# Transformer trunk with gated recurrence, sink attention and gated feed-forward layers

A Trainium2 kernel in Tile, and a series of changes to it. Each change is traced through the code, then its result is given.

The kernel carries six 128-row blocks of width 1024, 512 tokens of one sequence and 256 of another, through recurrent, attention and gated feed-forward layers. In the projections and feed-forward layers each float32 operand is split into a rounded part and a remainder, and three matmuls form each product. Most feed-forward tiles use seven block products, `p1` to `p7`, in place of eight: sums of weight blocks are formed while weights are staged, and differences of activations by `mix` or `sums`. `take`, `release` and `ahead` keep the staged weights within eight `w` buffers, and products accumulate in the eight PSUM banks of the `ps` tag. Tile orders every access through its dependencies, while the list `deferred` lets normalisation transposes and `sums` run between matmuls.

## The inputs

The reference program's inputs, by name, type and shape:

~~~text
x_prompt: float32 [1, 512, 1024]
x_sample: float32 [1, 256, 1024]
norm_g: float32 [2, 3, 1024]
final_norm_g: float32 [1024]
ffn_w1: float32 [2, 2, 1024, 5632]
ffn_w2: float32 [2, 2, 2816, 1024]
hg_w_in: float32 [1, 1024, 5120]
hg_w_o: float32 [1, 1024, 1024]
hg_g_norm: float32 [1, 1024]
hg_lb: float32 [2, 2, 1024]
sw_w_qkv: float32 [1, 1024, 1536]
sw_w_o: float32 [1, 1024, 1024]
sw_sinks: float32 [1, 16]
na_w_qkv: float32 [0, 1024, 3072]
na_w_o: float32 [0, 1024, 1024]
na_rpb: float32 [0, 16, 15, 31]
~~~

## The kernel

This version passes the check below. Parts that the changes do not touch are left out, as marked.

~~~python
import itertools
import math
from contextlib import ExitStack, nullcontext
import concourse.bass as bass
import concourse.tile as tile
from concourse import mybir
from concourse._compat import with_exitstack
F32 = mybir.dt.float32
F32R = mybir.dt.float32r
U8 = mybir.dt.uint8
AF = mybir.ActivationFunctionType
ALU = mybir.AluOpType
AX = mybir.AxisListType
P = 128
D = 1024
DFF = 2816
NC = D // P
NF = DFF // P
TA, TB = 512, 256
T = TA + TB
NBLK = T // P
EPS = 1e-6
HEADS = 8
LEVELS = 7
KV = 4
GQ = 4
HD = 64
RD = 16
NEG = -3.0e38
SEQS = ((0, TA), (TA, TB))
H = T // 2
HB = H // P
PLAIN = 2
GROUPS = (NF - PLAIN) // 4
WBUFS = 8
RAWBUFS = 4
SLOTS = 21
RING = 1024
PACKED = 1
UP = ("p1", "p7", "p2", "p5", "p4", "p6", "p3")
TOK = ("p1", "p2", "p7", "p6", "p5", "p4", "p3")
TCHAIN = {"p2": "p1", "p4": "p5", "p3": "p7"}
OUT = ("p1", "p2", "p3", "p7", "p6", "p4", "p5")
LEAD = ((0, 0), (0, 3), (0, 4), (1, 0))
DOWN = ("p1", "p2", "p5", "p4", "p7", "p6", "p3")
FACTOR = {"p1": "b00", "p2": "b10", "p3": "b11", "p4": "t4", "p5": "t1", "p6": "t2", "p7": "t3"}
class Trunk:
    def __init__(self, ctx, tc, consts):
        self.tc, self.nc = tc, tc.nc
        pool = lambda name, **kw: ctx.enter_context(tc.tile_pool(name=name, bufs=1, **kw))
        self.cp = pool("consts")
        self.xp = pool("xp")
        self.wp = pool("wp")
        self.tp = pool("tp")
        self.sp = pool("stats")
        self.ap = pool("arena")
        self.pp = pool("psum", space=bass.MemoryType.PSUM)
        self.dp = pool("dram", space=bass.MemoryType.DRAM)
        self.uid = 0
        self.deferred = []
        self.queue, self.loaded, self.staged, self.held = [], [], {}, 0
        self.setup(consts)
    def name(self, s):
        self.uid += 1
        return f"{s}_{self.uid}"
    def ps(self, n=512):
        t = self.pp.tile([P, 512], F32, tag="ps", name=self.name("ps"), bufs=8)
        return t[:, :n]
    def tmp(self, n, dt=F32):
        tag, bufs, size = ("tA", 8, TA) if n > TB else ("tB", 2, TB)
        t = self.tp.tile([P, size], dt, tag=tag, name=self.name(tag), bufs=bufs)
        return t[:, :n]
    def big(self, shape, dt=F32):
        return self.ap.tile(shape, dt, tag="big", name=self.name("big"), bufs=SLOTS)
    def stat(self, n, bufs=16):
        t = self.sp.tile([P, 8], F32, tag="stat", name=self.name("stat"), bufs=bufs)
        return t[:, :n]
    def xt(self):
        return self.xp.tile([P, D], F32, tag="x", name=self.name("x"), bufs=NBLK)
    def pairs(self, tiles):
        return [[(t[:, 0, lo : lo + n], t[:, 1, lo : lo + n]) for t in tiles] for lo, n in SEQS]
    def setup(self, consts):
        nc, cp = self.nc, self.cp
        self.consts = consts
        ident, rows = consts[0], consts[4]
        self.eps = cp.tile([P, 1], F32, name="eps")
        nc.vector.memset(self.eps, EPS)
        warm = self.stat(1)
        nc.scalar.activation(warm, self.eps, AF.Sqrt)
        raw = self.tmp(P)
        nc.scalar.dma_start(raw, ident)
        self.identr = cp.tile([P, P], F32R, name="ident_r")
        nc.vector.tensor_copy(self.identr, raw)
        self.ident = self.identr.bitcast(F32)
        n = sum(r.shape[0] for r in rows)
        cols = self.tmp(P)
        lo = 0
        for r in rows:
            nc.scalar.dma_start(cols[lo : lo + r.shape[0], :], r)
            lo += r.shape[0]
        pt = self.ps(n)
        nc.tensor.transpose(pt, cols[:n, :], self.ident[:n, :n])
        self.cols = cp.tile([P, n], F32, name="cols")
        nc.vector.tensor_copy(self.cols, pt)
    def load_tables(self):
        nc, cp = self.nc, self.cp
        sinks = self.consts[5]
        self.nsinks = cp.tile([P, KV * GQ], F32, name="nsinks")
        nc.scalar.dma_start(self.nsinks, sinks.partition_broadcast(P))
        nc.gpsimd.tensor_scalar(self.nsinks, self.nsinks, -1.0, 1.0, ALU.mult, ALU.mult)
    def load_masks(self):
        raw = self.big([P, LEVELS + 1, P])
        self.masks = self.tp.tile([P, LEVELS + 1, P], U8, tag="tB", name=self.name("masks"), bufs=2)
        self.nc.scalar.dma_start(raw, self.consts[1])
        self.nc.gpsimd.tensor_copy(self.masks, raw)
    def load_bands(self):
        t = self.big([P, 8 * RD + 3 * P])
        self.rope = t[:, : 8 * RD].rearrange("p (b i d) -> p b i d", i=2, d=RD)
        self.nc.scalar.dma_start(self.rope, self.consts[2])
        self.band = t[:, 8 * RD :]
        self.nc.scalar.dma_start(self.band, self.consts[3])
    def plan(self, key, src, shape):
        self.queue.append((key, (src,), shape, None))
    def plan_quad(self, key, srcs, shape, order):
        self.queue.append((key, srcs, shape, order))
    def into(self, out, src):
        self.nc.gpsimd.dma_start(out, src, accum_op=ALU.add)
    def load_next(self):
        key, srcs, shape, how = self.queue.pop(0)
        if how in (TOK, OUT):
            self.loaded.append((len(srcs), self.tok_steps(key, srcs, how)))
            return
        raws = []
        for src in srcs:
            t = self.wp.tile([P, 1024], F32, tag="wr", name=self.name("wr"), bufs=RAWBUFS)
            raw = t[:, : shape[0] * shape[1]].rearrange("p (a b) -> p a b", a=shape[0])
            if len(srcs) < 4:
                src = src.rearrange("(k p) c -> p k c", p=P)
            self.last_load = self.nc.sync.dma_start(raw, src)
            raws.append(raw)
        if len(raws) == 1:
            steps = self.plain_steps(key, raws[0], shape)
        else:
            steps = self.quad_steps(key, raws, srcs, how)
        self.loaded.append((len(raws), steps))
    def wtile(self):
        return self.wp.tile([P, 1024], F32R, tag="w", name=self.name("w"), bufs=WBUFS)
    def plain_steps(self, key, raw, shape):
        def go():
            n = shape[0] * shape[1]
            hi, lo = (self.wtile()[:, :n].rearrange("p (a b) -> p a b", a=shape[0]) for _ in range(2))
            self.nc.scalar.copy(hi, raw)
            self.nc.vector.tensor_sub(lo, raw, hi.bitcast(F32))
            self.staged[key] = (hi, lo, 2)
        return [(2, go)]
    def quad_steps(self, key, raws, srcs, order):
        nc = self.nc
        flat = lambda t: t.rearrange("p a b -> p (a b)")
        up = len(raws) == 2
        if up:
            a11, a12, a21, a22 = (flat(t[:, h : h + 4, :]) for t in raws for h in (0, 4))
            three = [srcs[1].rearrange("(k p) c -> p k c", p=P)[:, :4, :]]
# ... lines 163 to 166 left out
        for i, src in enumerate(three):
            t = self.wp.tile([P, 512], F32, tag="s3", name=self.name("s3"), bufs=2)
            self.last_load = nc.sync.dma_start(t.rearrange("p (a b) -> p a b", a=src.shape[1]), src)
            self.into(t, a11[:, i * 512 : (i + 1) * 512])
            s3.append(t)
        self.into(a21, a22)
        def split(name, srcs, eng=None):
            if up:
                w = self.wtile()
                hi, lo = w[:, :512], w[:, 512:]
            else:
                hi, lo = self.wtile(), self.wtile()
            n = srcs[0].shape[-1]
            for i, src in enumerate(srcs):
                h, l = (t[:, i * n : (i + 1) * n] for t in (hi, lo))
                nc.scalar.copy(h, src)
                (eng or nc.vector).tensor_sub(l, src, h.bitcast(F32))
            view = lambda t: t.rearrange("p (a b) -> p a b", a=4 if up else 2)
            self.staged[(*key, name)] = (view(hi), view(lo), 1 if up else 2)
        own = {"p1": [a11], "p2": [a12], "p3": [a12], "p4": [a22], "p5": [a21], "p6": [a11], "p7": s3}
        pin = self.tc.keep_in_program_order
        add = {"second": lambda: nc.vector.tensor_add(a11, a11, a21), "fourth": lambda: nc.vector.tensor_add(a12, a12, a11)}
        before = {} if up else {"p6": "second", "p3": "fourth"}
        behind = {"p5": "second", "p4": "fourth"} if up else {}
        def step(name):
            if name in before:
                pin(add[before[name]]())
            split(name, own[name], nc.gpsimd if up and name == "p5" else None)
            if name in behind:
                pin(add[behind[name]]())
        return [(1 if up else 2, lambda name=name: step(name)) for name in order]
    def tok_steps(self, key, srcs, order):
        nc = self.nc
        flat = lambda t: t.rearrange("p a b -> p (a b)")
        def fetch(src):
            t = self.wp.tile([P, 1024], F32, tag="wr", name=self.name("wr"), bufs=RAWBUFS)
            nc.sync.dma_start(t.rearrange("p (a b) -> p a b", a=2), src[0])
            parts = [[t], [self.tmp(512), self.tmp(512)]]
            for a, t in enumerate(parts[1]):
                self.last_load = nc.sync.dma_start(t, src[1][:, a, :])
            return parts
# ... lines 208 to 210 left out
        s3 = [
            [self.wp.tile([P, 512], F32, tag="s3", name=self.name("s3"), bufs=2) for _ in range(2)],
            [more[:, a, :] for a in range(2)],
        ]
        for kp in range(2):
            for a, t in enumerate(s3[kp]):
                self.last_load = nc.sync.dma_start(t, srcs[2][kp][:, a, :])
                self.into(t, a11[0][0][:, a * 512 : (a + 1) * 512] if kp == 0 else a11[1][a])
            for t, u in zip(a21[kp], a22[kp]):
                self.into(t, u)
        own = {"p1": a11, "p2": a12, "p3": a12, "p4": a22, "p5": a21, "p6": a11, "p7": s3}
        behind = {"p1": (a11, a21), "p2": (a12, a11)}
        def step(name, kp):
            hi, lo = self.wtile(), self.wtile()
            at = 0
            for src in own[name][kp]:
                n = src.shape[-1]
                h, l = (t[:, at : at + n] for t in (hi, lo))
                self.split(src, h, l)
                at += n
            view = lambda t: t.rearrange("p (a b) -> p a b", a=2)
            self.staged[(*key, name, kp)] = (view(hi), view(lo), 2)
            if name in behind:
                for t, u in zip(*(parts[kp] for parts in behind[name])):
                    self.into(t, u)
        return [(2, lambda name=name, kp=kp: step(name, kp)) for name in order for kp in range(2)]
    def stage_next(self):
        if not self.loaded:
            self.load_next()
        steps = self.loaded[0][1]
        n, go = steps.pop(0)
        go()
        self.held += n
        if not steps:
            self.loaded.pop(0)
        inuse = lambda e: e[0] if len(e[1]) > 4 or e[0] < 4 else 0
        while self.queue and sum(inuse(e) for e in self.loaded) + len(self.queue[0][1]) <= RAWBUFS:
            self.load_next()
    def take(self, key):
        while key not in self.staged:
            self.stage_next()
        return self.staged[key][:2]
    def release(self, key):
        self.held -= self.staged.pop(key)[2]
    def done(self, key):
        self.release(key)
        self.ahead()
    def ahead(self):
        while self.queue or self.loaded:
            if not self.loaded:
                self.load_next()
            if self.held + self.loaded[0][1][0][0] > WBUFS:
                return
            self.stage_next()
    def later(self, *steps):
        self.deferred += steps
    def run_later(self, n=1):
        for _ in range(min(n, len(self.deferred))):
            self.deferred.pop(0)()
    def mm3(self, out, a, b, first, last):
        nc = self.nc
        nc.tensor.matmul(out, a[0], b[0], start=first, stop=False)
        nc.tensor.matmul(out, a[0], b[1], start=False, stop=False)
        nc.tensor.matmul(out, a[1], b[0], start=False, stop=last)
    def split(self, src, hi, lo):
        self.nc.scalar.copy(hi, src)
        self.nc.vector.tensor_sub(lo, src, hi.bitcast(F32))
    def load_x(self, srcs):
        nc = self.nc
        self.x = [None] * NBLK
        last = None
        blocks = [srcs[s][lo : lo + P, :] for s, (_, n) in enumerate(SEQS) for lo in range(0, n, P)]
# ... lines 283 to 296 left out
        self.turn(0, 1, 0, True)
        with self.tc.issue_after(order):
            self.stage_next()
            self.stage_next()
        self.load_tables()
        def rest():
            for b in range(HB, NBLK):
                self.norm_block(b)
            for part in range(2):
                for kp in range(2):
                    self.block(part, 0, 0)
                    o = self.ops[(f"b{part}0", kp)].bitcast(F32)
                    nc.vector.tensor_add(self.tn[(part, 0)][:, kp], o[:, :, 0, :], o[:, :, 1, :])
        self.later(rest, lambda: self.turn(1, 0, 0), lambda: self.turn(1, 1, 0), self.sums)
    def norm_block(self, b, vector=False):
        nc = self.nc
        xn, r = self.big([P, D]), self.stat(1)
        if vector:
            nc.vector.tensor_tensor_reduce(xn, self.x[b], self.x[b], 1.0, 0.0, ALU.mult, ALU.add, r)
        else:
            nc.scalar.activation(xn, self.x[b], AF.Square, accum_out=r)
        last = nc.scalar.activation(r, r, AF.Sqrt, bias=self.eps, scale=1.0 / D).ins
        nc.vector.reciprocal(r, r)
        nc.vector.tensor_scalar(xn, self.x[b], r, None, ALU.mult)
        self.xn[b] = xn
        return last
    def turn(self, half, part, row, first=False):
        nc = self.nc
        feeds_ffn = row != 4
        if half == 0 and part == 0:
            if feeds_ffn:
                self.h = None
                self.ops = {}
                self.tn = {}
            else:
                self.h = [self.big([P, 2, T], F32R) for _ in range(NC)]
        for m in range(4 * part, 4 * part + 4):
            pt = self.ps(H)
            for i in range(HB):
                src = self.xn[HB * half + i][:, m * P : (m + 1) * P]
                nc.tensor.transpose(pt[:, i * P : (i + 1) * P], src, self.ident)
            g = self.cols[:, row * NC + m : row * NC + m + 1]
            if first:
                name, kp = f"b{part}{half}", m % 4 // 2
                if (name, kp) not in self.ops:
                    self.ops[(name, kp)] = self.big([P, 2, 2, H], F32R)
                hi, lo = self.operand(name, m % 4)
                nc.scalar.activation(hi, pt, AF.Copy, scale=g)
                nc.vector.scalar_tensor_tensor(lo, pt, g, hi.bitcast(F32), ALU.mult, ALU.subtract)
                continue
            if feeds_ffn:
                nc.scalar.activation(self.block(part, half, m % 4), pt, AF.Copy, scale=g)
                continue
            hi, lo = (self.h[m][:, i, half * H : (half + 1) * H] for i in range(2))
            nc.scalar.activation(hi, pt, AF.Copy, scale=g)
            nc.vector.scalar_tensor_tensor(lo, pt, g, hi.bitcast(F32), ALU.mult, ALU.subtract)
        if feeds_ffn and not first:
            for kp in range(2):
                self.put(f"b{part}{half}", kp, self.tn[(part, half)][:, kp])
    def block(self, part, half, k):
        if (part, half) not in self.tn:
            self.tn[(part, half)] = self.big([P, 2, 2, H])
        return self.tn[(part, half)][:, k // 2, k % 2, :]
    def put(self, name, kp, src, ops=None):
        if ops is None:
            ops = self.ops
        t = ops[(name, kp)] = self.big([P, 2, 2, H], F32R)
        self.split(src, t[:, :, 0, :], t[:, :, 1, :])
    def operand(self, name, k, ops=None):
        t = (ops or self.ops)[(name, k // 2)]
        return t[:, k % 2, 0, :], t[:, k % 2, 1, :]
    def mix(self, b11, b12, b21, b22, put, early=False):
        sub = self.nc.vector.tensor_sub
        sub(b22, b12, b22)
        sub(b12, b11, b12)
        if early:
            put("t3", b22)
            sub(b11, b11, b22)
            put("t2", b11)
            sub(b21, b21, b11)
            put("t4", b21)
            put("t1", b12)
            return
        put("t1", b12)
        sub(b11, b11, b22)
        sub(b21, b21, b11)
        put("t4", b21)
        put("t3", b22)
        put("t2", b11)
    def sums(self):
        for kp in range(2):
            tiles = (self.tn[(i // 2, i % 2)][:, kp] for i in range(4))
            self.mix(*tiles, lambda name, src: self.put(name, kp, src))
    def spill_factors(self):
        self.kept = {}
        for name in ("t3", "t2", "t1", "t4"):
            for kp in range(2):
                t = self.kept[(name, kp)] = self.dp.tile([P, 4 * H], F32, name=self.name("kept"))
                self.nc.gpsimd.dma_start(t, self.ops[(name, kp)].bitcast(F32).rearrange("p a b c -> p (a b c)"))
    def reload_factor(self, name):
        for kp in range(2):
            t = self.ops[(name, kp)] = self.big([P, 2, 2, H], F32R)
            self.nc.sync.dma_start(t.bitcast(F32).rearrange("p a b c -> p (a b c)"), self.kept[(name, kp)])
    xn = [None] * NBLK
    def after_block(self, b, row):
        if row is None:
            self.final_block(b)
            return
        self.norm_block(b)
        if b % HB < HB - 1:
            return
        half = b // HB
        self.later(lambda: self.turn(half, 0, row), lambda: self.turn(half, 1, row))
        if half and row != 4:
            self.later(self.sums)
    def plan_ffn(self, tag, w1, w2):
        def up(i):
            gate, up = (w1[:, c * P : (c + 1) * P] for c in (i, NF + i))
            if i < PLAIN:
                self.plan((tag, i, 0), gate, (NC, P))
                self.plan((tag, i, 1), up, (NC, P))
            else:
                self.plan_quad((tag, i), (gate, up), (NC, P), UP)
        for g in range(GROUPS):
            for i in range(4 * g, 4 * g + 4):
                up(i)
            rows = w2[4 * g * P : (4 * g + 4) * P, :].rearrange("(a k p) c -> k p a c", p=P, k=2)
            srcs = [rows[k][:, :, c * 512 : (c + 1) * 512] for c in range(2) for k in range(2)]
            self.plan_quad((tag, "down", g), srcs, (2, 512), DOWN)
        for i in range(NF - 2, NF):
            up(i)
        for c in range(2):
            self.plan((tag, "last", c), w2[(NF - 2) * P :, c * 512 : (c + 1) * 512], (2, 512))
    def up_plain(self, tag, j, half):
        pss = []
        for c in range(2):
            wh, wl = self.take((tag, j, c))
            ps = self.ps(H)
            for k in range(NC):
                b = self.operand(f"b{k // 4}{half}", k % 4)
                self.mm3(ps, (wh[:, k, :], wl[:, k, :]), b, k == 0, k == NC - 1)
                if half == 0 and k in (((), (2, 6)), ((3, 7), (3, 7)))[j][c]:
                    self.run_later()
            if half:
                self.done((tag, j, c))
            pss.append(ps)
        t = self.tmp(H)
        self.nc.scalar.activation(t, pss[0], AF.Silu)
        self.nc.vector.tensor_mul(t, t, pss[1])
        return t
    def product(self, key, name, src, ps, first, last):
        wh, wl = self.take((*key, name))
        for k in range(4):
            a, b = (wh[:, k, :], wl[:, k, :]), self.operand(src, k)
            for i, (x, y) in enumerate(((0, 0), (0, 1), (1, 0))):
                self.nc.tensor.matmul(
                    ps,
                    a[x],
                    b[y],
                    start=first and k == 0 and i == 0,
                    stop=k == 3 and i == 2,
                    skip_group_check=True,
                )
        self.release((*key, name))
    def up_pair(self, tag, j):
        nc = self.nc
        key = (tag, j)
        a, b, c, d = (self.ps(H) for _ in range(4))
        v, w, t = (self.tmp(H) for _ in range(3))
        p = lambda name, ps, first, last: self.product(key, name, FACTOR[name], ps, first, last)
        p("p1", a, True, False)
        nc.scalar.copy(v, a)
        self.ahead()
        p("p7", c, True, False)
        nc.scalar.copy(w, c)
        self.ahead()
        p("p2", a, False, True)
        nc.scalar.activation(a, a, AF.Silu)
        self.ahead()
        p("p5", d, True, False)
        nc.vector.tensor_sub(w, w, d)
        self.ahead()
        p("p4", c, False, True)
        p("p6", b, True, True)
        nc.vector.tensor_sub(v, v, b)
        nc.vector.tensor_sub(t, c, v)
        nc.vector.tensor_mul(t, t, a)
        yield t
        nc.vector.tensor_sub(w, w, v)
        self.ahead()
        p("p3", d, False, True)
        nc.vector.tensor_add(v, v, d)
        self.last_act = nc.scalar.activation(v, v, AF.Silu).ins
        self.last_dve = nc.vector.tensor_mul(w, v, w).ins
        yield w
        self.ahead()
    def down_quad(self, tag, g, hid):
        nc = self.nc
        cols = lambda b, c: self.x[b][:, c * 512 : (c + 1) * 512]
        if g == 0:
            for i in range(HB):
                x12, x21, x22 = cols(HB + i, 0), cols(i, 1), cols(HB + i, 1)
                nc.vector.tensor_add(x12, x12, x22)
                nc.vector.tensor_sub(x21, x21, x22)
        banks = {}
        for name in DOWN:
            wh, wl = self.take((tag, "down", g, name))
            chain = {"p2": "p1", "p4": "p5", "p3": "p7"}.get(name, name)
            for i in range(HB):
                if name == chain:
                    banks[(chain, i)] = self.ps()
                ps = banks[(chain, i)]
                sl = slice(i * P, (i + 1) * P)
                for kp in range(2):
                    h = hid[FACTOR[name]]
                    a, w = (h[:, kp, 0, sl], h[:, kp, 1, sl]), (wh[:, kp, :], wl[:, kp, :])
                    for q, (x, y) in enumerate(((0, 0), (0, 1), (1, 0))):
                        nc.tensor.matmul(
                            ps,
                            a[x],
                            w[y],
                            start=name == chain and kp == 0 and q == 0,
                            stop=kp == 1 and q == 2,
                            skip_group_check=True,
                        )
                x22 = cols(HB + i, 1)
                dst = {"p2": cols(i, 0), "p4": cols(i, 1), "p3": cols(HB + i, 0)}.get(name, x22)
                self.add_x(dst, ps, -0.5 if name in ("p1", "p5") else 0.5)
            self.done((tag, "down", g, name))
        if g == GROUPS - 1:
            for i in range(HB):
                x12, x21, x22 = cols(HB + i, 0), cols(i, 1), cols(HB + i, 1)
                nc.vector.tensor_sub(x12, x12, x22)
                nc.vector.tensor_add(x21, x21, x22)
    def add_x(self, x, ps, c):
        if c == 1.0:
            self.nc.vector.tensor_add(x, ps, x)
        else:
            self.nc.vector.scalar_tensor_tensor(x, ps, c, x, ALU.mult, ALU.add)
    def ffn(self, tag, next_row):
        for g in range(GROUPS):
            hid = {}
            def put(name, src, kp):
                if name not in hid:
                    hid[name] = self.big([P, 2, 2, H], F32R)
                self.split(src, hid[name][:, kp, 0, :], hid[name][:, kp, 1, :])
            def gather(ts, kp):
                self.mix(ts[0], ts[1], ts[2], ts[3], lambda name, src: put(name, src, kp))
            if g == 0:
                ts = {}
                for half in range(2):
                    for j in range(PLAIN):
                        t = ts[2 * j + half] = self.up_plain(tag, j, half)
                        name = f"b{j}{half}"
                        if name != "b01":
                            put(name, t, 0)
                gather(ts, 0)
                self.run_later(len(self.deferred))
            for kp in range(2):
                if g == 0 and kp == 0:
                    continue
                ts = []
                for j in range(2):
                    for half, t in enumerate(self.up_pair(tag, 4 * g + 2 * kp + j)):
                        ts.append(t)
                        name = f"b{j}{half}"
                        if name != "b01":
                            put(name, t, kp)
                gather(ts, kp)
            self.down_quad(tag, g, hid)
        hids = []
        for j in range(NF - 2, NF):
            hid = self.big([P, 2, T], F32R)
            for half, t in enumerate(self.up_pair(tag, j)):
                self.split(t, *(hid[:, i, half * H : (half + 1) * H] for i in range(2)))
            hids.append(hid)
        if next_row is None:
            self.load_final()
        banks = {}
        def add(b, k, hid):
            sl = slice(b * P, (b + 1) * P)
            for c in range(2):
                wh, wl = self.take((tag, "last", c))
                if k == 0:
                    banks[(b, c)] = self.ps()
                w = wh[:, k, :], wl[:, k, :]
                self.mm3(banks[(b, c)], (hid[:, 0, sl], hid[:, 1, sl]), w, k == 0, k == 1)
                if b == NBLK - 1 and k:
                    self.done((tag, "last", c))
        for b in range(NBLK):
            for i, k in (((0, 0), (1, 0), (0, 1)), ((1, 1),))[b] if b < 2 else ((b, 0), (b, 1)):
                add(i, k, hids[k])
            for c in range(2):
                self.add_x(self.x[b][:, c * 512 : (c + 1) * 512], banks[(b, c)], 0.5)
            self.after_block(b, next_row)
            if b >= 4:
                self.run_later()
    def spill_x(self):
        self.spill = self.dp.tile([NBLK, P, D], F32, name=self.name("spill"))
        for b in range(NBLK):
            self.nc.scalar.dma_start(self.spill[b], self.x[b])
        self.x = [None] * NBLK
    def reload_x(self, blocks=range(NBLK)):
        for b in blocks:
            self.x[b] = self.xt()
            self.nc.scalar.dma_start(self.x[b], self.spill[b])
    def plan_tok(self, tag, w, c0):
        for i in range(4):
            self.plan((tag, i), w[i * 256 : (i + 1) * 256, c0 : c0 + 512], (2, 512))
    def proj_tok(self, tag, evac):
        rest = None
        for gb in range(NBLK):
            s, b = (0, gb) if gb < 4 else (1, gb - 4)
            ps = self.ps()
            sl = slice(gb * P, (gb + 1) * P)
            for k in range(NC):
                key = (tag, k // 2)
                wh, wl = self.take(key)
# ... lines 615 to 617 left out
                else:
                    lo = gb % HB * P
                    a = tuple(t[:, lo : lo + P] for t in self.operand(f"b{k // 4}{gb // HB}", k % 4))
                self.mm3(ps, a, c, k == 0, k == NC - 1)
                if k == 5:
                    self.run_later()
                if k % 2:
                    if gb == NBLK - 1:
                        self.done(key)
                    if k < NC - 1:
                        yield
            if rest:
                rest()
            rest = evac(s, b, ps)
            if rest and gb == NBLK - 1:
                self.later(rest)
            yield
    @staticmethod
    def weave(main, feed, pieces, steps=LEVELS + 1, also=None):
        used = 0
        for i, _ in enumerate(main):
            if also:
                also(i)
            while used * steps < (i + 1) * pieces:
                used += 1
                next(feed, None)
    @staticmethod
    def drain(it):
        for _ in it:
            pass
    def lower_bounds(self, row0):
        nc = self.nc
        a = self.cols[:, row0 : row0 + 32].rearrange("p (d l h) -> p d l h", d=2, l=2)
        buf = self.cp.tile([P, 6, 2, HEADS], F32, name="lb_buf")
        mx, e0, e1, den, lb, om = (buf[:, i] for i in range(6))
# ... lines 653 to 662 left out
        self.lb, self.om_lb = lb, om
    def tok_quad(self, key, order, chains, ops, evac, seed=None):
        nc = self.nc
        banks, used = {}, []
        for name in order:
            ws = [self.take((*key, name, kp)) for kp in range(2)]
            chain = chains.get(name, name)
            for i in range(HB):
                fresh = (chain, i) not in banks
                if fresh:
                    banks[(chain, i)] = self.ps()
                ps = banks[(chain, i)]
                if seed:
                    seed(name, i, ps)
                sl = slice(i * P, (i + 1) * P)
                for k in range(4):
                    h, l = self.operand(FACTOR[name], k, ops)
                    wh, wl = (t[:, k % 2, :] for t in ws[k // 2])
                    for q, (x, y) in enumerate(((h, wh), (h, wl), (l, wh))):
                        nc.tensor.matmul(
                            ps,
# ... lines 684 to 734 left out
    def halves(self, t, l, par, d):
        return t[:, d, :].rearrange("p (b g j) -> p b g j", g=2, j=1 << l)[:, :, par, :]
    def scan_scores(self, pss, lhs, rhs):
        nc = self.nc
        for b in range(NBLK):
            s, i = (0, b) if b < 4 else (1, b - 4)
            nc.tensor.matmul(pss[s][:, i * P : (i + 1) * P], lhs(b), rhs(b), start=True, stop=True)
    def hgrn_scan(self, hd, v):
# ... lines 743 to 747 left out
        blk = lambda t, b: t[:, b * P : (b + 1) * P]
        def put(level, pss):
            for s, (off, n) in enumerate(SEQS):
                dst = A[:, off : off + n]
                if level == 0:
                    nc.vector.tensor_copy(dst, pss[s])
                    continue
                nb = n // P
                m = self.masks[:, level, :].unsqueeze(1).to_broadcast([P, nb, P])
                r = lambda t: t.rearrange("p (b j) -> p b j", b=nb)
                nc.vector.copy_predicated(r(dst), m, r(pss[s]))
        def picked(t, J):
            return bass.AP(t.tensor, t.offset, [list(t.ap[0]), [2 * J, T // (2 * J)], [T + J, 2], [1, J]])
        def packed(t, J):
            return t.rearrange("p (b g j) -> p b g j", g=2, j=J)
# ... lines 763 to 769 left out
            def rhs(b):
                if J <= PACKED:
                    return blk(qop, b)
                return bass.AP(
                    q.tensor, q.offset + b * P, [list(q.ap[0]), [2 * J, P // (2 * J)], [T + J, 2], [1, J]]
                )
# ... lines 776 to 799 left out
        S = self.big([P, 12, P])
# ... lines 801 to 848 left out
        def chunk(h, c):
            lo = c * D + h * P
            self.plan(("hgrn", h, c), w_in[:, lo : lo + P], (NC, P))
        for h, c in LEAD:
            chunk(h, c)
        def quad(key, w, order):
            rows = w.rearrange("(k m a p) c -> k m p a c", k=2, m=2, p=P)
            srcs = [[rows[k][m][:, :, c * 512 : (c + 1) * 512] for m in range(2)] for c in range(2) for k in range(2)]
            self.plan_quad(key, srcs, None, order)
# ... lines 858 to 864 left out
    def plan_out(self, tag, w_o):
        for half in range(2):
            for c in range(2):
                for i in range(2):
                    lo = half * 512 + i * 256
                    self.plan((tag, half, c, i), w_o[lo : lo + 256, c * 512 : (c + 1) * 512], (2, 512))
    def plan_swa(self, w_qkv, w_o):
        for tag, c in (("kv", D), ("q0", 0), ("q1", 512)):
            self.plan_tok(tag, w_qkv, c)
        self.plan_out("sw_o", w_o)
    def hgrn(self, lb_row, gn_row, next_row):
# ... lines 876 to 879 left out
        self.hss = self.cp.tile([P, HEADS, NBLK], F32, name="hss")
# ... lines 881 to 888 left out
        def vtile(b):
            if b not in vs:
                vs[b] = self.xt()
            return vs[b]
# ... lines 893 to 913 left out
        def stream():
            for h in range(1, HEADS):
                for c in (0, 3, 4):
                    if (h, c) not in LEAD:
                        yield from self.hgrn_chunk(h, heads[h], c, range(2))
                self.hgrn_gates(h, heads[h])
        rs = self.cp.tile([P, HEADS, NBLK], F32, name="hrs")
        def rstds(a, b):
            r = rs[:, a:b, :]
            nc.scalar.activation(r, self.hss[:, a:b, :], AF.Sqrt, bias=self.eps, scale=1.0 / P)
            nc.vector.reciprocal(r, r)
# ... lines 925 to 957 left out
        def gated(half, part, i):
            b = half * HB + i
            sg = gq["s22" if half and part else f"x{part + 1}{half + 1}"][:, i]
            u = vs[b][:, part * 512 : (part + 1) * 512]
            nc.vector.tensor_mul(u, u, sg)
        def scaled(first, last):
            for b in range(NBLK):
                for h in range(first, last):
                    u = vs[b][:, h * P : (h + 1) * P]
                    nc.scalar.activation(u, u, AF.Copy, scale=rs[:, h, b : b + 1])
# ... lines 968 to 981 left out
        def mixed(kp):
            tiles = (un[(i // 2, i % 2)][:, kp] for i in range(4))
            self.mix(*tiles, lambda name, src: self.put(name, kp, src, uops), True)
        def gate():
            need = {"p1": "t3", "p2": "t2", "p7": "t1", "p6": "t4"}
            for at in self.tok_quad(("g",), TOK, TCHAIN, self.ops, evac_g):
                if at[1:] == (HB - 1, 1) and at[0] in need:
                    self.reload_factor(need[at[0]])
                yield at
# ... lines 991 to 1013 left out
        def seed_o(name, i, ps):
            src = {"p6": "first", "p4": "sum", "p5": "sum"}.get(name)
            if src:
                nc.scalar.activation(ps, oq[src][:, i], AF.Copy, scale=-1.0 if name == "p5" else 1.0)
# ... lines 1018 to 1062 left out
    def transpose_r(self, dst, src):
        self.nc.tensor.transpose(dst.bitcast(F32R), src, self.identr)
# ... lines 1065 to 1084 left out
            def rest():
                for g in range(KV):
                    pt = self.ps(256)
                    for i in range(2):
                        self.transpose_r(pt[:, i * P : (i + 1) * P], st[:, g, i, :])
                    nc.scalar.copy(kT[g][:, :, gb * P : (gb + 1) * P], pt.rearrange("p (a b) -> p a b", a=2))
# ... lines 1091 to 1093 left out
        def put_q(half):
            def f(s, b, ps):
                gb = SEQS[s][0] // P + b
                if half and gb % 3 == 0:
                    hold.append(self.big([P, 3, 512]))
                t = hold[gb // 3][:, gb % 3] if half else self.xt()[:, :512]
                self.rotate(ps, 512 // HD, b, t)
                for gg in range(2):
                    qtok[(s, b, half * 2 + gg)] = t[:, gg * 256 : (gg + 1) * 256]
            hold = []
            return f
        tiles = [None] * NC
        of = {}
        def units(gs):
            def alloc(g):
                if g not in of:
                    of[g] = self.big([P, 2, T])
                return of[g]
            for g in gs:
                for s, (off, n) in enumerate(SEQS):
                    for b in range(n // P):
                        q = lambda s=s, b=b, g=g: qtok[(s, b, g)]
                        yield Unit(self, s, b, g, q, kT, vv, lambda g=g: alloc(g))
        def split_out(g, i, s):
            off, n = SEQS[s]
            if s == 0:
                tiles[2 * g + i] = self.big([P, 2, T], F32R)
            hi, lo = (tiles[2 * g + i][:, half, off : off + n] for half in range(2))
            self.split(of[g][:, i, off : off + n], hi, lo)
# ... lines 1123 to 1175 left out
    def load_final(self):
        self.g_final = self.big([P, D])
        with self.tc.issue_after(self.last_load.ins):
            self.nc.sync.dma_start(self.g_final, self.out_args[0].partition_broadcast(P))
    def pipeline(self, units, extra):
        events = []
        def at(step, rank, *calls):
            events.append((step, rank, len(events), calls))
# ... lines 1184 to 1203 left out
class Unit:
# ... lines 1205 to 1215 left out
    def query(self):
        k = self.k
        q = self.q().rearrange("p (h d) -> p h d", d=HD)
        st = k.wp.tile([P, 512], F32R, tag="s3", name=k.name("s3"), bufs=2)
        self.st = st.rearrange("p (h d) -> p h d", d=P)
        k.split(q, self.st[:, :, :HD], self.st[:, :, HD:])
    def turn(self):
        k, nc = self.k, self.k.nc
        pt = k.ps()
        for i in range(GQ):
            k.transpose_r(pt[:, i * P : (i + 1) * P], self.st[:, i, :])
        self.qT = k.tmp(512, F32R)
        nc.scalar.copy(self.qT, pt)
# ... lines 1229 to 1248 left out
    def exps(self, i):
        p = self.sc[:, i, : self.nk]
        self.k.nc.scalar.activation(
            p, p, AF.Exp, bias=self.nm[:, i : i + 1], scale=-1.0, accum_out=self.den[:, i : i + 1]
        )
    def sink(self):
        nc = self.k.nc
        nc.vector.tensor_sub(self.sk, self.nm, self.k.nsinks[:, self.g * GQ : (self.g + 1) * GQ])
        nc.scalar.activation(self.sk, self.sk, AF.Exp)
    def denominator(self):
        nc = self.k.nc
        den, sk = self.den, self.sk
        nc.vector.tensor_add(den, den, sk)
        nc.vector.reciprocal(den, den)
        for i in range(GQ):
            p = self.sc[:, i, : self.nk]
            nc.gpsimd.tensor_scalar(p, p, den[:, i : i + 1], 1.0, ALU.mult, ALU.mult)
    def probs(self, j):
        k = self.k
        pt = k.ps()
        for i in range(GQ):
            k.nc.tensor.transpose(pt[:, i * P : (i + 1) * P], self.sc[:, i, j * P : (j + 1) * P], k.ident)
        hi, lo = k.tmp(512, F32R), k.tmp(512, F32R)
        k.split(pt, hi, lo)
        self.split[j] = (hi, lo)
    def values(self, j):
        k, nc = self.k, self.k.nc
        if j == 0:
            self.po = k.ps()
        gb = self.off // P + self.k0 + j
        v = self.vv[gb // 3][:, gb % 3, self.g, :]
        hi, lo = self.split[j]
        nc.tensor.matmul(self.po, v, hi, start=(j == 0), stop=False)
        nc.tensor.matmul(self.po, v, lo, start=False, stop=(j == self.nkb - 1))
# ... lines 1283 to 1366 left out
_INS = [
# ... lines 1368 to 1381 left out
_OUTS = [((1, TA, D), "float32"), ((1, TB, D), "float32")]
def kernel(**inputs):
# ... lines 1384 to 1392 left out
    for name, a in given.items():
        arrays[f"in_{name}_dram"] = a
        args.append(nc.dram_tensor(f"in_{name}_dram", a.shape, _mybir.dt.from_np(a.dtype), kind="ExternalInput").ap())
    for i, (shape, dtype) in enumerate(_OUTS):
        dt = _mybir.dt.from_np(_np.dtype(dtype))
        args.append(nc.dram_tensor(f"out_{i}_dram", shape, dt, kind="ExternalOutput").ap())
# ... lines 1399 to 1404 left out
~~~

## The check

Each version is built for the chip and then run in the instruction-level simulator with its race detector on. The run must end, and the outputs must be finite and agree with the reference within bounds. A version can fail by a data race (a PSUM bank conflict among them), a semaphore race, a deadlock, NaN or inf, wrong values, a read of memory that it has not written, or a refusal by the build. The simulator fills memory that was never written with NaN and refuses most reads of bytes that still belong to an earlier tile. Tile gives a tile its slot at its first write; tiles of one tag take their slots in the order in which the code first writes them, while other ready work may be reordered; a deadlock over slots is found when the kernel is built.

## Change 1, to the kernel above

~~~diff
--- before.py
+++ after.py
@@ -30,7 +30,7 @@
 SEQS = ((0, TA), (TA, TB))
 H = T // 2
 HB = H // P
-PLAIN = 2
+PLAIN = 1
 GROUPS = (NF - PLAIN) // 4
 WBUFS = 8
 RAWBUFS = 4
@@ -38,6 +38,7 @@
 RING = 1024
 PACKED = 1
 UP = ("p1", "p7", "p2", "p5", "p4", "p6", "p3")
+UP_OPEN = ("p1", "p2", "p7", "p5", "p4", "p6", "p3")
 TOK = ("p1", "p2", "p7", "p6", "p5", "p4", "p3")
 TCHAIN = {"p2": "p1", "p4": "p5", "p3": "p7"}
 OUT = ("p1", "p2", "p3", "p7", "p6", "p4", "p5")
@@ -427,15 +428,17 @@
             up(i)
         for c in range(2):
             self.plan((tag, "last", c), w2[(NF - 2) * P :, c * 512 : (c + 1) * 512], (2, 512))
-    def up_plain(self, tag, j, half):
+    def up_plain(self, tag, j, half, between=None):
         pss = []
         for c in range(2):
+            if c and between:
+                between()
             wh, wl = self.take((tag, j, c))
             ps = self.ps(H)
             for k in range(NC):
                 b = self.operand(f"b{k // 4}{half}", k % 4)
                 self.mm3(ps, (wh[:, k, :], wl[:, k, :]), b, k == 0, k == NC - 1)
-                if half == 0 and k in (((), (2, 6)), ((3, 7), (3, 7)))[j][c]:
+                if half == 0 and c and k in (2, 6):
                     self.run_later()
             if half:
                 self.done((tag, j, c))
@@ -458,21 +461,28 @@
                     skip_group_check=True,
                 )
         self.release((*key, name))
-    def up_pair(self, tag, j):
+    def up_first(self, tag, j):
+        a, v = self.ps(H), self.tmp(H)
+        self.product((tag, j), "p1", FACTOR["p1"], a, True, False)
+        self.nc.scalar.copy(v, a)
+        self.ahead()
+        return a, v
+    def up_second(self, tag, j, a):
+        self.product((tag, j), "p2", FACTOR["p2"], a, False, True)
+        self.nc.scalar.activation(a, a, AF.Silu)
+        self.ahead()
+    def up_pair(self, tag, j, opened=None):
         nc = self.nc
         key = (tag, j)
-        a, b, c, d = (self.ps(H) for _ in range(4))
-        v, w, t = (self.tmp(H) for _ in range(3))
+        a, v = opened or self.up_first(tag, j)
+        b, c, d = (self.ps(H) for _ in range(3))
+        w, t = (self.tmp(H) for _ in range(2))
         p = lambda name, ps, first, last: self.product(key, name, FACTOR[name], ps, first, last)
-        p("p1", a, True, False)
-        nc.scalar.copy(v, a)
-        self.ahead()
         p("p7", c, True, False)
         nc.scalar.copy(w, c)
         self.ahead()
-        p("p2", a, False, True)
-        nc.scalar.activation(a, a, AF.Silu)
-        self.ahead()
+        if not opened:
+            self.up_second(tag, j, a)
         p("p5", d, True, False)
         nc.vector.tensor_sub(w, w, d)
         self.ahead()
@@ -494,10 +504,11 @@
         nc = self.nc
         cols = lambda b, c: self.x[b][:, c * 512 : (c + 1) * 512]
         if g == 0:
-            for i in range(HB):
-                x12, x21, x22 = cols(HB + i, 0), cols(i, 1), cols(HB + i, 1)
-                nc.vector.tensor_add(x12, x12, x22)
-                nc.vector.tensor_sub(x21, x21, x22)
+            with self.tc.issue_after(self.begun):
+                for i in range(HB):
+                    x12, x21, x22 = cols(HB + i, 0), cols(i, 1), cols(HB + i, 1)
+                    nc.vector.tensor_add(x12, x12, x22)
+                    nc.vector.tensor_sub(x21, x21, x22)
         banks = {}
         for name in DOWN:
             wh, wl = self.take((tag, "down", g, name))
@@ -542,27 +553,26 @@
                 self.split(src, hid[name][:, kp, 0, :], hid[name][:, kp, 1, :])
             def gather(ts, kp):
                 self.mix(ts[0], ts[1], ts[2], ts[3], lambda name, src: put(name, src, kp))
-            if g == 0:
-                ts = {}
-                for half in range(2):
-                    for j in range(PLAIN):
-                        t = ts[2 * j + half] = self.up_plain(tag, j, half)
-                        name = f"b{j}{half}"
-                        if name != "b01":
-                            put(name, t, 0)
-                gather(ts, 0)
-                self.run_later(len(self.deferred))
             for kp in range(2):
-                if g == 0 and kp == 0:
-                    continue
                 ts = []
-                for j in range(2):
-                    for half, t in enumerate(self.up_pair(tag, 4 * g + 2 * kp + j)):
-                        ts.append(t)
-                        name = f"b{j}{half}"
-                        if name != "b01":
-                            put(name, t, kp)
+                def keep(t, j):
+                    name = f"b{j}{len(ts) % 2}"
+                    ts.append(t)
+                    if name != "b01":
+                        put(name, t, kp)
+                begin = g == 0 and kp == 0
+                if begin:
+                    opened = []
+                    keep(self.up_plain(tag, 0, 0, lambda: opened.extend(self.up_first(tag, 1))), 0)
+                    self.up_second(tag, 1, opened[0])
+                    self.run_later(len(self.deferred))
+                    keep(self.up_plain(tag, 0, 1), 0)
+                for j in range(begin, 2):
+                    for t in self.up_pair(tag, 4 * g + 2 * kp + j, opened if begin else None):
+                        keep(t, j)
                 gather(ts, kp)
+                if begin:
+                    self.begun = self.last_dve
             self.down_quad(tag, g, hid)
         hids = []
         for j in range(NF - 2, NF):
@@ -582,7 +592,7 @@
                 w = wh[:, k, :], wl[:, k, :]
                 self.mm3(banks[(b, c)], (hid[:, 0, sl], hid[:, 1, sl]), w, k == 0, k == 1)
                 if b == NBLK - 1 and k:
-                    self.done((tag, "last", c))
+                    self.release((tag, "last", c))
         for b in range(NBLK):
             for i, k in (((0, 0), (1, 0), (0, 1)), ((1, 1),))[b] if b < 2 else ((b, 0), (b, 1)):
                 add(i, k, hids[k])
@@ -591,6 +601,7 @@
             self.after_block(b, next_row)
             if b >= 4:
                 self.run_later()
+        self.ahead()
     def spill_x(self):
         self.spill = self.dp.tile([NBLK, P, D], F32, name=self.name("spill"))
         for b in range(NBLK):
~~~

The change makes only the first FFN column tile plain, opens the next tile's `p1` and `p2` products around the plain tile's first half, and postpones some additions and staging. Two things are to be checked: whether the plain weights and the opened tile's factors fit together in the `w` slots, and whether `run_later` forms every operand before `up_plain` and `up_pair` read it.

`plan_ffn` plans tile 0 as `(tag, 0, 0)` and `(tag, 0, 1)`, two `w` tiles each, and tile 1 as seven factors of one `w` tile each. `between()` runs `up_first` while both plain weights are held: 4 slots, and `p1` makes 5. The take of `p2` needs `p7` staged before it, so after the release of `p1` the need is 4 + 2 = 6. `ahead` returns once `held` plus the next step exceeds `WBUFS`, so eight slots suffice, and half 1 frees the plain weights through `done`.

`up_plain(tag, 0, 0)`, `p1` and `p2` read only `b00` and `b10`, the names that the kernel above also reads ahead of its first `run_later`. `self.run_later(len(self.deferred))` then empties the list, so `turn(1, ...)` and `self.sums` are emitted before half 1 reads `b01` and `b11` and before `p7` reads `t3`.

Bank `a` stays one tile from `p1` to `p2`. `keep` appends b00, b01, b10, b11, the order that `gather` hands to `mix`.

Verdict: it passes the check.

Result: the version passed the check.

## Change 2, on top of change 1

~~~diff
--- before.py
+++ after.py
@@ -385,9 +385,16 @@
         put("t3", b22)
         put("t2", b11)
     def sums(self):
-        for kp in range(2):
-            tiles = (self.tn[(i // 2, i % 2)][:, kp] for i in range(4))
-            self.mix(*tiles, lambda name, src: self.put(name, kp, src))
+        b11, b12, b21, b22 = (self.tn[(i // 2, i % 2)] for i in range(4))
+        def form(name, t, a, b):
+            for kp in range(2):
+                self.nc.vector.tensor_sub(t[:, kp], a[:, kp], b[:, kp])
+            return lambda: [self.put(name, kp, t[:, kp]) for kp in range(2)]
+        form("t3", b22, b12, b22)()
+        form("t1", b12, b11, b12)()
+        t2 = form("t2", b11, b11, b22)
+        form("t4", b21, b21, b11)()
+        t2()
     def spill_factors(self):
         self.kept = {}
         for name in ("t3", "t2", "t1", "t4"):
@@ -417,7 +424,7 @@
                 self.plan((tag, i, 0), gate, (NC, P))
                 self.plan((tag, i, 1), up, (NC, P))
             else:
-                self.plan_quad((tag, i), (gate, up), (NC, P), UP)
+                self.plan_quad((tag, i), (gate, up), (NC, P), UP_OPEN if i == PLAIN else UP)
         for g in range(GROUPS):
             for i in range(4 * g, 4 * g + 4):
                 up(i)
@@ -592,7 +599,7 @@
                 w = wh[:, k, :], wl[:, k, :]
                 self.mm3(banks[(b, c)], (hid[:, 0, sl], hid[:, 1, sl]), w, k == 0, k == 1)
                 if b == NBLK - 1 and k:
-                    self.release((tag, "last", c))
+                    self.done((tag, "last", c))
         for b in range(NBLK):
             for i, k in (((0, 0), (1, 0), (0, 1)), ((1, 1),))[b] if b < 2 else ((b, 0), (b, 1)):
                 add(i, k, hids[k])
@@ -601,7 +608,6 @@
             self.after_block(b, next_row)
             if b >= 4:
                 self.run_later()
-        self.ahead()
     def spill_x(self):
         self.spill = self.dp.tile([NBLK, P, D], F32, name=self.name("spill"))
         for b in range(NBLK):
~~~

The change rewrites `sums` to form each difference over both `kp` halves, stages tile `PLAIN` in `UP_OPEN` order, and restores `done` for the last weights. Two things are to be checked: whether each in-place subtraction in `form` reads `tn` tiles that still hold the values it needs, and whether `UP_OPEN` keeps the "second" and "fourth" additions ahead of `p6` and `p3`.

`sums` binds `b11, b12, b21, b22` to `tn[(0, 0)]`, `tn[(0, 1)]`, `tn[(1, 0)]` and `tn[(1, 1)]`. The first `form` overwrites `b22` with b12 − b22 while `b12` is raw. The second overwrites `b12` with b11 − b12 while `b11` is raw. The third subtracts the new `b22` from `b11`, and the fourth subtracts the new `b11` from the raw `b21`. Each covers both `kp` halves, and the delayed `t2()` reads a `b11` that nothing has written since. These are the four differences of `mix`.

Tile `PLAIN`, tile 1, is staged as p1, p2, p7, p5, p4, p6, p3, the order in which `up_first`, `up_second` and `up_pair` take it. `behind` puts "second" after `p5` and "fourth" after `p4`. So `a11` is split raw for `p1` and summed for `p6`; `a12` is split raw for `p2` and summed for `p3`, and "fourth" reads the summed `a11`.

`done` for the last weights releases two slots and calls `ahead`, which stops at `WBUFS`.

Verdict: it passes the check.

Result: the version passed the check.

## Change 3, to the kernel above

This one passes the check and is taken as given; some later changes start from it.

~~~diff
--- before.py
+++ after.py
@@ -37,7 +37,7 @@
 SLOTS = 21
 RING = 1024
 PACKED = 1
-UP = ("p1", "p7", "p2", "p5", "p4", "p6", "p3")
+UP = ("p1", "p5", "p6", "p2", "p7", "p3", "p4")
 TOK = ("p1", "p2", "p7", "p6", "p5", "p4", "p3")
 TCHAIN = {"p2": "p1", "p4": "p5", "p3": "p7"}
 OUT = ("p1", "p2", "p3", "p7", "p6", "p4", "p5")
@@ -57,6 +57,7 @@
         self.pp = pool("psum", space=bass.MemoryType.PSUM)
         self.dp = pool("dram", space=bass.MemoryType.DRAM)
         self.uid = 0
+        self.wide = []
         self.deferred = []
         self.queue, self.loaded, self.staged, self.held = [], [], {}, 0
         self.setup(consts)
@@ -70,6 +71,8 @@
         tag, bufs, size = ("tA", 8, TA) if n > TB else ("tB", 2, TB)
         t = self.tp.tile([P, size], dt, tag=tag, name=self.name(tag), bufs=bufs)
         return t[:, :n]
+    def seeded(self):
+        return self.wide.pop(0) if self.wide else self.ps(H)
     def big(self, shape, dt=F32):
         return self.ap.tile(shape, dt, tag="big", name=self.name("big"), bufs=SLOTS)
     def stat(self, n, bufs=16):
@@ -187,7 +190,7 @@
         pin = self.tc.keep_in_program_order
         add = {"second": lambda: nc.vector.tensor_add(a11, a11, a21), "fourth": lambda: nc.vector.tensor_add(a12, a12, a11)}
         before = {} if up else {"p6": "second", "p3": "fourth"}
-        behind = {"p5": "second", "p4": "fourth"} if up else {}
+        behind = {"p1": "second", "p2": "fourth"} if up else {}
         def step(name):
             if name in before:
                 pin(add[before[name]]())
@@ -443,6 +446,8 @@
         t = self.tmp(H)
         self.nc.scalar.activation(t, pss[0], AF.Silu)
         self.nc.vector.tensor_mul(t, t, pss[1])
+        if half and j == PLAIN - 1:
+            self.wide += pss
         return t
     def product(self, key, name, src, ps, first, last):
         wh, wl = self.take((*key, name))
@@ -461,34 +466,35 @@
     def up_pair(self, tag, j):
         nc = self.nc
         key = (tag, j)
-        a, b, c, d = (self.ps(H) for _ in range(4))
-        v, w, t = (self.tmp(H) for _ in range(3))
+        a, d = (self.ps(H) for _ in range(2))
+        b, c = (self.seeded() for _ in range(2))
+        t, v, w = (self.tmp(H) for _ in range(3))
         p = lambda name, ps, first, last: self.product(key, name, FACTOR[name], ps, first, last)
         p("p1", a, True, False)
-        nc.scalar.copy(v, a)
+        nc.scalar.activation(b, a, AF.Copy, scale=-1.0)
         self.ahead()
-        p("p7", c, True, False)
-        nc.scalar.copy(w, c)
+        p("p5", d, True, False)
+        nc.scalar.copy(w, d)
+        self.ahead()
+        p("p6", b, False, True)
+        nc.scalar.copy(c, b)
+        nc.scalar.copy(v, b)
         self.ahead()
         p("p2", a, False, True)
-        nc.scalar.activation(a, a, AF.Silu)
+        nc.scalar.activation(t, a, AF.Silu)
         self.ahead()
-        p("p5", d, True, False)
-        nc.vector.tensor_sub(w, w, d)
+        p("p7", c, False, False)
+        nc.vector.tensor_sub(w, c, w)
+        self.ahead()
+        p("p3", d, False, True)
+        nc.vector.tensor_sub(v, d, v)
+        self.last_act = nc.scalar.activation(v, v, AF.Silu).ins
+        nc.vector.tensor_mul(w, v, w)
+        yield 1, w
         self.ahead()
         p("p4", c, False, True)
-        p("p6", b, True, True)
-        nc.vector.tensor_sub(v, v, b)
-        nc.vector.tensor_sub(t, c, v)
-        nc.vector.tensor_mul(t, t, a)
-        yield t
-        nc.vector.tensor_sub(w, w, v)
-        self.ahead()
-        p("p3", d, False, True)
-        nc.vector.tensor_add(v, v, d)
-        self.last_act = nc.scalar.activation(v, v, AF.Silu).ins
-        self.last_dve = nc.vector.tensor_mul(w, v, w).ins
-        yield w
+        self.last_dve = nc.vector.tensor_mul(t, c, t).ins
+        yield 0, t
         self.ahead()
     def down_quad(self, tag, g, hid):
         nc = self.nc
@@ -504,7 +510,8 @@
             chain = {"p2": "p1", "p4": "p5", "p3": "p7"}.get(name, name)
             for i in range(HB):
                 if name == chain:
-                    banks[(chain, i)] = self.ps()
+                    if (chain, i) not in banks:
+                        banks[(chain, i)] = self.ps()
                 ps = banks[(chain, i)]
                 sl = slice(i * P, (i + 1) * P)
                 for kp in range(2):
@@ -541,7 +548,7 @@
                     hid[name] = self.big([P, 2, 2, H], F32R)
                 self.split(src, hid[name][:, kp, 0, :], hid[name][:, kp, 1, :])
             def gather(ts, kp):
-                self.mix(ts[0], ts[1], ts[2], ts[3], lambda name, src: put(name, src, kp))
+                self.mix(*(ts[i] for i in range(4)), lambda name, src: put(name, src, kp))
             if g == 0:
                 ts = {}
                 for half in range(2):
@@ -555,10 +562,10 @@
             for kp in range(2):
                 if g == 0 and kp == 0:
                     continue
-                ts = []
+                ts = {}
                 for j in range(2):
-                    for half, t in enumerate(self.up_pair(tag, 4 * g + 2 * kp + j)):
-                        ts.append(t)
+                    for half, t in self.up_pair(tag, 4 * g + 2 * kp + j):
+                        ts[2 * j + half] = t
                         name = f"b{j}{half}"
                         if name != "b01":
                             put(name, t, kp)
@@ -567,7 +574,7 @@
         hids = []
         for j in range(NF - 2, NF):
             hid = self.big([P, 2, T], F32R)
-            for half, t in enumerate(self.up_pair(tag, j)):
+            for half, t in self.up_pair(tag, j):
                 self.split(t, *(hid[:, i, half * H : (half + 1) * H] for i in range(2)))
             hids.append(hid)
         if next_row is None:
@@ -584,7 +591,7 @@
                 if b == NBLK - 1 and k:
                     self.done((tag, "last", c))
         for b in range(NBLK):
-            for i, k in (((0, 0), (1, 0), (0, 1)), ((1, 1),))[b] if b < 2 else ((b, 0), (b, 1)):
+            for i, k in (((0, 0), (1, 0), (2, 0), (0, 1)), ((1, 1),), ((2, 1),))[b] if b < 3 else ((b, 0), (b, 1)):
                 add(i, k, hids[k])
             for c in range(2):
                 self.add_x(self.x[b][:, c * 512 : (c + 1) * 512], banks[(b, c)], 0.5)
~~~

## Change 4, on top of change 3

~~~diff
--- before.py
+++ after.py
@@ -37,7 +37,7 @@
 SLOTS = 21
 RING = 1024
 PACKED = 1
-UP = ("p1", "p5", "p6", "p2", "p7", "p3", "p4")
+UP = ("p1", "p7", "p2", "p5", "p4", "p6", "p3")
 TOK = ("p1", "p2", "p7", "p6", "p5", "p4", "p3")
 TCHAIN = {"p2": "p1", "p4": "p5", "p3": "p7"}
 OUT = ("p1", "p2", "p3", "p7", "p6", "p4", "p5")
@@ -510,8 +510,7 @@
             chain = {"p2": "p1", "p4": "p5", "p3": "p7"}.get(name, name)
             for i in range(HB):
                 if name == chain:
-                    if (chain, i) not in banks:
-                        banks[(chain, i)] = self.ps()
+                    banks[(chain, i)] = self.ps()
                 ps = banks[(chain, i)]
                 sl = slice(i * P, (i + 1) * P)
                 for kp in range(2):
~~~

The change puts the `UP` staging order back to the original, leaves the reordered `up_pair`, and drops the guard around bank allocation in `down_quad`. Two things are to be checked: whether factors staged ahead of their product in `up_pair` fit in the `WBUFS` slots, and whether the additions behind `p1` and `p2` fall between the raw and summed splits of `a11` and `a12`.

`UP` is p1, p7, p2, p5, p4, p6, p3, while `up_pair` takes p1, p5, p6, p2, p7, p3, p4. Each factor is one `w` tile. The take of `p5` needs `p7`, `p2` and `p5` staged; after its release the take of `p6` needs `p4` and `p6` as well. That makes four: `p7`, `p2`, `p4`, `p6`. Later `p3` joins `p4`. The next tile's factors follow `p3`, so a take never needs more than one tile's seven, and `ahead` stops at eight. A further tile takes a free slot whose product has already been emitted.

"second" follows `p1` in staging order, so `a11` is raw for `p1` and summed for `p6`. "fourth" follows `p2`, third in the order, so `a12` is raw there and holds the sum at `p3`, seventh. `p7`, `p5` and `p4` split `s3`, `a21` and `a22`, which neither addition writes.

In `down_quad`, `banks` starts empty and `name == chain` holds once per `(chain, i)`, so the dropped guard was always true.

Verdict: it passes the check.

Result: the version passed the check.

## Change 5, on top of change 4

~~~diff
--- before.py
+++ after.py
@@ -37,7 +37,7 @@
 SLOTS = 21
 RING = 1024
 PACKED = 1
-UP = ("p1", "p7", "p2", "p5", "p4", "p6", "p3")
+UP = ("p1", "p5", "p6", "p2", "p7", "p3", "p4")
 TOK = ("p1", "p2", "p7", "p6", "p5", "p4", "p3")
 TCHAIN = {"p2": "p1", "p4": "p5", "p3": "p7"}
 OUT = ("p1", "p2", "p3", "p7", "p6", "p4", "p5")
~~~

The change sets the staging order `UP` to the order in which `up_pair` takes its factors, and touches nothing else. Two things are to be checked: whether "second" and "fourth", placed behind `p1` and `p2`, run before `p6` and `p3` are split, and whether each opening factor in `down_quad` allocates its bank exactly once per block without the guard.

`stage_next` pops the steps in the order p1, p5, p6, p2, p7, p3, p4, and `behind` in the version it starts from is `{"p1": "second", "p2": "fourth"}`. Step 1 splits raw `a11` and then adds `a21` to it; step 3 splits that sum for `p6`. Step 4 splits raw `a12` and then adds the summed `a11`; step 6 splits the result for `p3`. `p5`, `p7` and `p4` split `a21`, `s3` and `a22`, which neither addition writes. `up_pair` takes its factors in the same order, so no factor has to wait staged for one behind it.

`down_quad` sets `banks = {}` on entry. In `DOWN` the names equal to their chain are `p1`, `p5`, `p7` and `p6`. Each meets each `i` of `range(HB)` once: 4 × 3 = 12 tiles, none taken twice. `p2`, `p4` and `p3` map to `p1`, `p5` and `p7`, which stand earlier in `DOWN`, and find the open bank. `p7` and `p6` together hold six of the eight buffers.

Verdict: it passes the check.

Result: the version passed the check.

## Change 6, to the kernel above

~~~diff
--- before.py
+++ after.py
@@ -37,7 +37,8 @@
 SLOTS = 21
 RING = 1024
 PACKED = 1
-UP = ("p1", "p7", "p2", "p5", "p4", "p6", "p3")
+UP = ("p1", "p5", "p6", "p2", "p7", "p3", "p4")
+UP_OPEN = ("p1", "p2", "p5", "p6", "p3", "p7", "p4")
 TOK = ("p1", "p2", "p7", "p6", "p5", "p4", "p3")
 TCHAIN = {"p2": "p1", "p4": "p5", "p3": "p7"}
 OUT = ("p1", "p2", "p3", "p7", "p6", "p4", "p5")
@@ -57,6 +58,7 @@
         self.pp = pool("psum", space=bass.MemoryType.PSUM)
         self.dp = pool("dram", space=bass.MemoryType.DRAM)
         self.uid = 0
+        self.wide = []
         self.deferred = []
         self.queue, self.loaded, self.staged, self.held = [], [], {}, 0
         self.setup(consts)
~~~

The change gives `UP` a new staging order and adds `UP_OPEN` and an empty list `wide`, neither of which the printed code reads. Two things are to be checked: whether the factors that `up_pair` takes out of staging order fit in the `WBUFS` slots, and whether "fourth" has been added to `a12` before `p3` is split from it.

Each factor of an up tile takes one `w` tile. `up_pair` takes p1, p7, p2, p5, p4, p6, p3, while `UP` now stages p1, p5, p6, p2, p7, p3, p4. The take of `p7` needs four tiles staged: `p5`, `p6`, `p2`, `p7`. When `p7`, `p2` and `p5` have been released, the take of `p4` needs `p3` and `p4` beside `p6`, three tiles. Eight slots hold this, and `ahead` never goes beyond them.

In the up case `before` is empty and `behind` is `{"p5": "second", "p4": "fourth"}`. "second" runs after step 2, so `p6` in step 3 splits the summed `a11`. "fourth" runs after `p4`, step 7, but `p3` is step 6. Its split therefore copies the raw `a12`, and the addition comes when no step reads `a12` any more.

`up_pair` multiplies this factor by `b11` into `d`, and `nc.vector.tensor_add(v, v, d)` makes the gate of half 1 without the summed `a11` term. Every paired tile yields a wrong `w`, so tokens 384 to 767, in both outputs, are wrong.

Verdict: it gives wrong values.

Result: the version gave wrong values.

~~~text
output 0 (1, 512, 1024): relative error 5.822e-01 (under 2e-2 is asked for); farthest at (0, 423, 182): -1.2010375261306763 for 135.0347442626953
output 1 (1, 256, 1024): relative error 1.078e+00 (under 2e-2 is asked for); farthest at (0, 253, 841): 87.54547119140625 for -55.57480239868164
~~~

## Change 7, on top of change 4

~~~diff
--- before.py
+++ after.py
@@ -37,7 +37,7 @@
 SLOTS = 21
 RING = 1024
 PACKED = 1
-UP = ("p1", "p7", "p2", "p5", "p4", "p6", "p3")
+UP = ("p1", "p5", "p6", "p2", "p7", "p3", "p4")
 TOK = ("p1", "p2", "p7", "p6", "p5", "p4", "p3")
 TCHAIN = {"p2": "p1", "p4": "p5", "p3": "p7"}
 OUT = ("p1", "p2", "p3", "p7", "p6", "p4", "p5")
@@ -190,7 +190,7 @@
         pin = self.tc.keep_in_program_order
         add = {"second": lambda: nc.vector.tensor_add(a11, a11, a21), "fourth": lambda: nc.vector.tensor_add(a12, a12, a11)}
         before = {} if up else {"p6": "second", "p3": "fourth"}
-        behind = {"p1": "second", "p2": "fourth"} if up else {}
+        behind = {"p5": "second", "p4": "fourth"} if up else {}
         def step(name):
             if name in before:
                 pin(add[before[name]]())
@@ -446,8 +446,6 @@
         t = self.tmp(H)
         self.nc.scalar.activation(t, pss[0], AF.Silu)
         self.nc.vector.tensor_mul(t, t, pss[1])
-        if half and j == PLAIN - 1:
-            self.wide += pss
         return t
     def product(self, key, name, src, ps, first, last):
         wh, wl = self.take((*key, name))
~~~

The change sets `UP` to the order of `up_pair`, moves the "second" and "fourth" additions behind `p5` and `p4`, and stops filling `wide`. Two things are to be checked: whether `a12` already holds the "fourth" sum when `p3` is split, and whether banks that `seeded` now takes from `ps` have written-bits set wherever `p6` and `p7` accumulate.

The steps of an up tile run as p1, p5, p6, p2, p7, p3, p4. "second" stands behind `p5`, so `p6` splits the summed `a11`. "fourth" stands behind `p4`, the last step, while `p3` is the sixth. `split` for `p3` therefore copies `a12` without the summed `a11`. In `up_pair` that product goes into `d`, and `nc.vector.tensor_sub(v, d, v)` makes the gate of half 1 from it. Every paired tile multiplies a wrong `v` into `w`, which spoils tokens 384 to 767.

`wide` stays empty, so `seeded` always returns `self.ps(H)`. After the last bank of `turn` come five or six plain banks, `a`, and then the first pair's `b`, which gets one of the last two banks of `turn` if the eight buffers are reused in turn. That bank's three transposes left only 128 columns set, so `p6` overwrites the copied −p1 in the others.

That second fault touches one pair per layer. The first is met earlier: by the time the last plain weight is done, `ahead` has staged all seven factors, the raw `p3` included, before the pair's first product.

Verdict: it gives wrong values.

Result: the version gave wrong values.

~~~text
output 0 (1, 512, 1024): relative error 6.727e-01 (under 2e-2 is asked for); farthest at (0, 502, 633): 43.2275276184082 for -100.90471649169922
output 1 (1, 256, 1024): relative error 1.083e+00 (under 2e-2 is asked for); farthest at (0, 253, 841): 86.58304595947266 for -55.57480239868164
~~~

## Change 8, on top of change 3

~~~diff
--- before.py
+++ after.py
@@ -57,7 +57,6 @@
         self.pp = pool("psum", space=bass.MemoryType.PSUM)
         self.dp = pool("dram", space=bass.MemoryType.DRAM)
         self.uid = 0
-        self.wide = []
         self.deferred = []
         self.queue, self.loaded, self.staged, self.held = [], [], {}, 0
         self.setup(consts)
@@ -71,8 +70,6 @@
         tag, bufs, size = ("tA", 8, TA) if n > TB else ("tB", 2, TB)
         t = self.tp.tile([P, size], dt, tag=tag, name=self.name(tag), bufs=bufs)
         return t[:, :n]
-    def seeded(self):
-        return self.wide.pop(0) if self.wide else self.ps(H)
     def big(self, shape, dt=F32):
         return self.ap.tile(shape, dt, tag="big", name=self.name("big"), bufs=SLOTS)
     def stat(self, n, bufs=16):
@@ -446,8 +443,6 @@
         t = self.tmp(H)
         self.nc.scalar.activation(t, pss[0], AF.Silu)
         self.nc.vector.tensor_mul(t, t, pss[1])
-        if half and j == PLAIN - 1:
-            self.wide += pss
         return t
     def product(self, key, name, src, ps, first, last):
         wh, wl = self.take((*key, name))
@@ -466,8 +461,7 @@
     def up_pair(self, tag, j):
         nc = self.nc
         key = (tag, j)
-        a, d = (self.ps(H) for _ in range(2))
-        b, c = (self.seeded() for _ in range(2))
+        a, b, c, d = (self.ps(H) for _ in range(4))
         t, v, w = (self.tmp(H) for _ in range(3))
         p = lambda name, ps, first, last: self.product(key, name, FACTOR[name], ps, first, last)
         p("p1", a, True, False)
@@ -522,10 +516,14 @@
                             ps,
                             a[x],
                             w[y],
-                            start=name == chain and kp == 0 and q == 0,
+                            start=name == chain != "p6" and kp == 0 and q == 0,
                             stop=kp == 1 and q == 2,
                             skip_group_check=True,
                         )
+                if name == "p7":
+                    f = banks[("p6", i)] = self.ps()
+                    nc.scalar.copy(f, ps)
+                    continue
                 x22 = cols(HB + i, 1)
                 dst = {"p2": cols(i, 0), "p4": cols(i, 1), "p3": cols(HB + i, 0)}.get(name, x22)
                 self.add_x(dst, ps, -0.5 if name in ("p1", "p5") else 0.5)
~~~

The change removes `wide` and `seeded`, takes all four `up_pair` banks from `ps`, and in `down_quad` copies `p7` into a bank onto which `p6` accumulates. Two things are to be checked: whether banks `b` and `c` have written-bits set over `H` columns when products accumulate there, and whether each bank `f` has them set over all 512 columns.

All products into `b` and `c` run with `first` False; `b` is seeded by `nc.scalar.activation(b, a, AF.Copy, scale=-1.0)`. The Trainium skill, "PSUM — Partial Sum Buffer", states that ScalarE writes set no written-bits and that a matmul without start overwrites where the bit is clear. `turn(1, 1, ...)`, run during tile 0 or 1, starts three 128-column transposes in each bank; each clears the bank, so only columns 256 to 383 stay set. After its last bank come five or six plain banks, `a`, then `b`. If the eight `ps` buffers are reused in turn, the first pair's `b` gets one of its last two banks. `p6` overwrites −p1 in columns 0 to 255, and `c`, `v` and `w` inherit this: tokens 0 to 255 and 384 to 639 go wrong, in both outputs.

The first `f` of group 0 comes eight first writes after the second pair's `c`, whose buffer a plain bank last started over 384 columns. There `p6` overwrites the copied `p7` in columns 384 to 511. This second fault comes later, since `down_quad` follows the pairs.

Verdict: it gives wrong values.

Result: the version gave wrong values.

~~~text
output 0 (1, 512, 1024): relative error 5.256e-01 (under 2e-2 is asked for); farthest at (0, 387, 350): 32.36733627319336 for -59.96632385253906
output 1 (1, 256, 1024): relative error 4.143e-01 (under 2e-2 is asked for); farthest at (0, 72, 724): 52.12676239013672 for -23.66703224182129
~~~

## Change 9, to the kernel above

~~~diff
--- before.py
+++ after.py
@@ -515,7 +515,7 @@
                             ps,
                             a[x],
                             w[y],
-                            start=name == chain and kp == 0 and q == 0,
+                            start=name == chain != "p6" and kp == 0 and q == 0,
                             stop=kp == 1 and q == 2,
                             skip_group_check=True,
                         )
~~~

The change makes the first `p6` matmul of each block in `down_quad` run without the start flag, while the other chain openers keep it. Two things are to be checked: whether the comparison `name == chain != "p6"` still starts every other chain, and whether the bank that `p6` takes from `ps` holds nothing that its matmuls would add to the product.

`name == chain != "p6"` is a chained comparison: it holds when `name == chain` and `chain != "p6"`. `p1`, `p5` and `p7` still start at `kp == 0` and `q == 0`. `p2`, `p4` and `p3` join those chains and never started. Only `p6` changes.

For `p6`, `banks[(chain, i)] = self.ps()` takes a fresh tile, and its first write is a matmul whose start flag is now false. No copy or memset comes before it. In group 0, nine banks of `p1`, `p5` and `p7` have by then been opened on eight buffers, after those of the plain and paired tiles, and the three of `p7` are still open for `p3`. The buffer of `p6` therefore held an earlier tile, whose started matmuls left written-bits set.

The Trainium skill, "PSUM — Partial Sum Buffer", states that a matmul without the start flag accumulates where the bit is set. The matmul must read the earlier tile's sums, and the simulator refuses that read. On a chip the old sums would enter `x22` through `add_x`.

Verdict: it reads memory that it has not written, or goes out of bounds.

Result: the version read memory that it had not written, or went out of bounds.

~~~text
RuntimeError: Attempt to read data for psum tensor ps_163_1030 (id: 43) accessed memory that's potentially conflicting with
  - ps_145_895 (line 67, id: 35)
~~~
